# A change to a kernel

A Trainium2 kernel in Tile. Each change is traced through the code before it is run; then its result is given, and at the end why.

## The inputs

From the reference program:

~~~python
D_MODEL = 1024
BATCH = 1
SEQ = 512
DEPTH = 1
D_MIX = D_MODEL
MLA_HEADS = 4
MLA_NOPE = 128
MLA_ROPE = 64
MLA_QK = MLA_NOPE + MLA_ROPE
MLA_V = 128
MLA_Q_LORA = 384
MLA_KV_LORA = 256
DIFF_HEADS = 4
DIFF_DQK = 64
DIFF_DV = 2 * DIFF_DQK
IN_MLA = MLA_Q_LORA + MLA_KV_LORA + MLA_ROPE
IN_DIFF_Q = DIFF_HEADS * 2 * DIFF_DQK
IN_DIFF_V = DIFF_HEADS * DIFF_DV
IN_COLS = IN_MLA + 2 * IN_DIFF_Q + IN_DIFF_V
ROPE_THETA = 10000.0
Q_BLOCK = 128
RMS_EPS = 1e-6
PEER_HEADS = 8
PEER_NKEYS = 128
PEER_EXPERTS = PEER_NKEYS * PEER_NKEYS
PEER_DK_HALF = 128
PEER_TOPK = 16
PEER_CHUNK = 128
ADA_INIT = 0.2
DEPTH_2 = 2
N_A_LAYERS = DEPTH_2 // 2
N_B_LAYERS = DEPTH_2 - N_A_LAYERS
EPS = 1e-6
EXPAND = 2
CONV_D = EXPAND * D_MODEL
CONV_WIDTH = 3
N_HEADS = 16
HEAD_DIM = D_MODEL // N_HEADS
N_KV_GROUPS = 4
HEADS_PER_GROUP = N_HEADS // N_KV_GROUPS
ATTN_D = N_HEADS * HEAD_DIM
KV_D = N_KV_GROUPS * HEAD_DIM
N_BRANCH = 3
N_KV_STREAMS = 6
ROT_DIM = HEAD_DIM // 4
CMP_BLOCK = 32
def setup_inputs(seed=0):
    out = dict(first_inputs(seed))
    for name, value in second_inputs(seed + 1).items():
        if name != "x":
            out[name + "_2"] = value
    return out
def setup_inputs(seed=0):
    import zlib
    import numpy as np
    out = dict(_drawn_inputs(seed))
    spreads = {}
    factors = {'norm1_g': 8.0,
     'mla_q_lat_g': 8.0,
     'mla_w_q_up': 3.76,
     'mla_kv_lat_g': 8.0,
     'mla_q_g': 8.0,
     'mla_k_g': 8.0,
     'diff_q_g': 8.0,
     'diff_k_g': 8.0,
     'diff_lq1': 62.761,
     'diff_lk1': 6.235,
     'diff_lq2': 5.731,
     'diff_lk2': 2.947,
     'diff_subln_g': 8.0,
     'norm2_g': 8.0,
     'a_norm_2': 5.342,
     'kv_norm_2': 64.0,
     'cmp_pos_k_2': 58.207,
     'cmp_pos_v_2': 30.624,
     'b_norm_2': 64.0,
     'final_norm_2': 29.814}
    for name, (base, spread) in spreads.items():
        noise = np.random.default_rng([zlib.crc32(name.encode()), seed]).standard_normal(out[name].shape)
        drawn = base * np.exp(spread * noise) if base else spread * noise
        out[name] = __import__('jax').numpy.asarray(drawn.astype(out[name].dtype))
    for name, factor in factors.items():
        out[name] = (out[name] * factor).astype(out[name].dtype)
    return out
~~~

## The kernel

This version passes the check below. Parts that the changes do not touch are left out, as marked.

~~~python
import math
from contextlib import ExitStack
import numpy as np
import concourse.bass as bass
import concourse.tile as tile
from concourse import mybir
from concourse._compat import with_exitstack
F32 = mybir.dt.float32
F32R = mybir.dt.float32r
BF = mybir.dt.bfloat16
I32 = mybir.dt.int32
U32 = mybir.dt.uint32
AF = mybir.ActivationFunctionType
OP = mybir.AluOpType
AX = mybir.AxisListType
PSUM = bass.MemoryType.PSUM
DRAM = bass.MemoryType.DRAM
P = 128
S = 512
NT = S // P
D = 1024
KD = D // P
EPS = 1e-6
# ... lines 24 to 29 stand in the diff
GU = 1.6
VB = 8
NGA = 2
A4 = 1.2
NR = ()
QB = (3, 0, 2, 1)
SB = 4
PB = 2
OB = 2
TR = ()
A5 = 1.2
# ... lines 41 to 50 left out
ALL = slice(0, S)
HALVES = (slice(0, HALF), slice(HALF, S))
class Ctx:
    LOAD_AHEAD = 2
    SPLIT_AHEAD = 1
    def __init__(self, tc, a):
# ... lines 57 to 59 left out
        self.raw, self.hl = {}, {}
        self.bg, self.bg2 = [], []
        self.vpool = None
        self.rate2 = 0
        self.norm = self.behind = None
        self.credit = self.credit2 = 0
    def add_unit(self, key, srcs, n, split=True, shape=None):
        self.pos[key] = len(self.units)
        self.units.append((key, srcs, n, split))
    def _load(self, i):
        key, src, n, split = self.units[i]
        if self.vpool is not None and key[0] == "V":
# ... lines 72 to 75 left out
        if len(src.shape) == 3:
            view = view.rearrange("p (a b) -> p a b", a=src.shape[1])
        self.nc.sync.dma_start(view, src)
        self.raw[i] = t
    def _split(self, i):
        key, src, n, split = self.units[i]
        if not split:
            return
        r = self.raw.pop(i)
        hi = self.wpool.tile([P, 1024], F32R, name="whi", bufs=self.SPLIT_AHEAD + 2)
        lo = self.wpool.tile([P, 1024], F32R, name="wlo", bufs=self.SPLIT_AHEAD + 2)
        self.nc.scalar.activation(hi[:, :n], r[:, :n], AF.Copy)
        self.last = self.nc.vector.tensor_tensor(lo[:, :n], r[:, :n], hi[:, :n].bitcast(F32), op=OP.subtract)
        if self.behind is not None:
# ... lines 90 to 110 left out
    def later(self, gen):
        self.bg.append(gen)
# ... lines 113 to 129 left out
    def drain2(self):
        while self.bg2:
            self.credit2 = self._work(self.bg2, 1.0)
# ... lines 133 to 137 left out
    def drain_to(self, n):
        while len(self.bg) > n:
            self.credit = self._work(self.bg, 1.0)
    def drain(self):
        while self.bg:
            self.credit = self._work(self.bg, 1.0)
# ... lines 144 to 155 left out
    def gemm_halves(self, jobs, act, done=None, after=None):
        jobs = [(o, [(self.get(key), k0) for key, k0 in us]) for o, us in jobs]
# ... lines 158 to 168 left out
    def gemm_t(self, keys, outs, act, N, pump=3.0):
# ... lines 170 to 178 left out
    def halves(self, hi, lo, src, eng=None):
        self.nc.scalar.activation(hi, src, AF.Copy)
        self.nc.vector.tensor_tensor(lo, src, hi.bitcast(F32), op=OP.subtract)
    def rstd(self, ssq, n, out):
        self.nc.scalar.activation(out, ssq, AF.Sqrt, bias=self.eps, scale=1.0 / n)
        self.nc.vector.reciprocal(out, out)
class Modulation:
# ... lines 186 to 198 left out
    def later(self, j, room, ps):
        c, nc, acc = self.c, self.c.nc, room()
        for k in range(KD):
            w = c.wpool.tile([P, 1024], F32, name="wraw", bufs=c.LOAD_AHEAD + 2)
            nc.sync.dma_start(w, c.a["ada_w"][k * P:(k + 1) * P, j * D:(j + 1) * D])
            yield 0.0
            self.add(acc, w, k)
            yield 1.2
        for b in range(KD):
            nc.tensor.matmul(ps[:, b:b + 1], acc[:, b * P:(b + 1) * P], c.ones[:, 0:1], start=True, stop=True)
        o = slice(8 * j, 8 * j + 8)
        nc.vector.tensor_tensor(self.mod[:, o], ps, self.b[:, o], op=OP.add)
        yield 0.1
def bcast(ap, n):
    return bass.AP(tensor=ap.tensor, offset=ap.offset, ap=[[0, n]] + list(ap.ap))
def load_consts(c, ctx):
# ... lines 215 to 222 left out
    c.identb = cp.tile([P, P], BF, name="identb")
    nc.vector.tensor_copy(c.identb, c.ident)
    c.maskb = cp.tile([P, P], BF, name="maskb")
    nc.gpsimd.memset(c.maskb, 0.0)
    nc.gpsimd.affine_select(c.maskb, c.maskb, pattern=[[-1, P]], compare_op=OP.is_ge, fill=NEG,
                            base=0, channel_multiplier=1)
class Norm:
    def __init__(self, c, psp, x, ps="ps", bufs=None):
        self.c, self.x = c, x
        self.bank = lambda: psp.tile([P, S], F32, name=ps, bufs=bufs)
        self.scope = ExitStack()
        c.ctx.push(self.scope)
        self.pool = self.scope.enter_context(c.tc.tile_pool(name="norm", bufs=1, side="right"))
        self.acc = self.pool.tile([P, S], F32, name="acc")
        self.r = self.pool.tile([P, S], F32, name="r")
        self.rows = slice(0, P)
        root = self.pool.tile([P, 1], F32, name="root")
        c.nc.scalar.activation(root, c.eps, AF.Sqrt)
    def square(self, k, ts, first=False):
        nc = self.c.nc
        for t in range(ts.start, ts.stop, HALF):
            a, x = self.acc[:, t:t + HALF], self.x[:, k, t:t + HALF]
            if first:
                nc.scalar.activation(a, x, AF.Square)
            else:
                sq = self.pool.tile([P, HALF], F32, name="sq", bufs=2)
                nc.scalar.activation(sq, x, AF.Square)
                nc.vector.tensor_tensor(a, a, sq, op=OP.add)
    def finish(self, ts):
        nc, pool = self.c.nc, self.pool
        for t in range(ts.start, ts.stop, HALF):
# ... lines 254 to 259 left out
            nc.scalar.activation(y, pb[:, HALF:HALF + n], AF.Sqrt, bias=self.c.eps, scale=1.0 / D)
            nc.vector.tensor_scalar(v, pb[:, HALF:HALF + n], 1.0 / D, EPS, op0=OP.mult, op1=OP.add)
            nc.vector.reciprocal(y, y)
# ... lines 263 to 266 left out
            nc.vector.tensor_tensor(d, self.c.ident[:, None, :].to_broadcast([P, n, P]),
                                    y[:, :, None].to_broadcast([P, n, P]), op=OP.mult)
            nc.tensor.matmul(pb[:, :HALF], self.c.ones, d.rearrange("p t n -> p (t n)"), start=True, stop=True)
            nc.scalar.activation(self.r[:, t:t + HALF], pb[:, :HALF], AF.Copy)
        return self
    def whole(self):
        nc, row = self.c.nc, self.bank()
        for k in range(KD):
            sq = self.pool.tile([P, S], F32, name="sqs", bufs=2)
            nc.scalar.activation(sq, self.x[:, k, :], AF.Square)
            nc.tensor.matmul(row[0:1, :], self.c.ones[:, 0:1], sq, start=k == 0, stop=k == KD - 1)
        self.rows = slice(0, 1)
        nc.scalar.activation(self.acc[0:1, :], row[0:1, :], AF.Copy)
        return self.finish(ALL)
    def scale(self, k, ts, g, sh, act):
        c, nc = self.c, self.c.nc
        t1 = self.pool.tile([P, S], F32, name="nt", bufs=2)[:, :ts.stop - ts.start]
        nc.vector.scalar_tensor_tensor(t1, self.x[:, k, ts], g[:, k:k + 1], self.r[:, ts], op0=OP.mult, op1=OP.mult)
        hi, lo = act[0][:, k, ts], act[1][:, k, ts]
        if sh is None:
            c.halves(hi, lo, t1)
        else:
            nc.scalar.activation(hi, t1, AF.Identity, bias=sh[:, k:k + 1])
            c.last = nc.vector.scalar_tensor_tensor(lo, t1, sh[:, k:k + 1], hi.bitcast(F32), op0=OP.add, op1=OP.subtract)
    def apply(self, g, sh, act):
# ... lines 292 to 307 stand in the diff
        for s in range(len(stages) - 1, -1, -1):
            j = step - s
            if 0 <= j < n:
                st[j] = stages[s](j, st.get(j))
        if bg:
# ... lines 313 to 320 stand in the diff
        g1n = pool.tile([P, KD], F32, name="g1n")
        nc.gpsimd.dma_start(g1n, a["norm1_g"])
        modps = psm.tile([P, 48], F32, name="modps")
        act = (pool.tile([P, KD, S], F32R, name="act_hi"), pool.tile([P, KD, S], F32R, name="act_lo"))
        norm = Norm(c, psp, xres).whole()
        first = pool.tile([P, NT, S], F32, name="vM").rearrange("p (h j) n -> p h j n", h=2)
        two = [pool.tile([P, NT, 768], F32, name="raw", bufs=2).rearrange("p t n -> p (t n)") for _ in range(2)]
        ring = [t[:, i * D:(i + 1) * D] for i in range(3) for t in two]
        for n in ("qT", "kT"):
            t = pool.tile([P, 4, S], F32, name=n).rearrange("p t n -> p (t n)")
            ring += [t[:, :D], t[:, D:]]
        ge = pool.tile([P, KD], F32, name="ge")
        both = lambda t: t[:, 0:2 * KD].rearrange("p (j b) -> p j b", j=2)
        for hf in range(2):
            for k in range(KD):
                w = ring[(hf * KD + k) % len(ring)].rearrange("p (j n) -> p j n", j=2)
                src = a["ada_w"][k * P:(k + 1) * P, 0:2 * D].rearrange("p (j n) -> p j n", j=2)
                ada_dma = nc.sync.dma_start(w, src[:, :, hf * S:(hf + 1) * S])
                op = ada.add(first[:, hf], w, k)
                if hf == 0 and k == SP0:
                    c.behind = op
                if hf == 1 and k == SP1:
                    c.in_turn(op, c.last)
            for k in range(4 * hf, 4 * hf + 4):
                if k % 2 == 0:
                    for b in (k, k + 1):
                        for j in range(2):
                            nc.tensor.matmul(modps[:, j * KD + b:j * KD + b + 1],
                                             first[:, hf, j, (b % 4) * P:(b % 4 + 1) * P], c.ones[:, 0:1], start=True,
                                             stop=True)
                    two_ = slice(k, k + 2)
                    nc.vector.tensor_tensor(both(mod)[:, :, two_], both(modps)[:, :, two_], both(ada.b)[:, :, two_],
# ... lines 353 to 355 left out
                if hf and k == 4:
                    c.behind = op
                norm.scale(k, ALL, ge, mod, act)
            if hf == 0:
                last = c.last
                c.ahead(("w_in", 2, 0))
# ... lines 362 to 374 left out
        g_mq = gload("mla_q_g", 192)
# ... lines 376 to 381 left out
        scope.close()
        norm.scope.close()
        pool1 = scope.enter_context(tc.tile_pool(name="pa1", bufs=1))
        SC_M, SC_D = 192.0 ** -0.5, 64.0 ** -0.5
        table(nc.vector.tensor_scalar(g_mq, g_mq, SC_M, None, op0=OP.mult))
        table(nc.vector.tensor_scalar(g_dq, g_dq, SC_D, None, op0=OP.mult))
        table(nc.vector.tensor_scalar(g_sub, g_sub, 1.0 - LAMBDA_INIT, None, op0=OP.mult))
        table(nc.vector.tensor_tensor(g_mq[:, :128], g_mq[:, :128], g_mk[:, :128], op=OP.mult))
        def rope_tab(name, g):
            t = pool.tile([P, 2, NT, 64], F32, name="rt_" + name)
            for hf in range(2):
                o = slice(hf * 32, hf * 32 + 32)
                q = slice(32 - hf * 32, 64 - hf * 32)
                gb = g[:, None, o].to_broadcast([P, NT, 32])
                go = g[:, None, q].to_broadcast([P, NT, 32])
                table(nc.vector.tensor_tensor(t[:, 0, :, o], rope[:, :, 0:32], gb, op=OP.mult))
                if hf == 0:
# ... lines 399 to 403 left out
        rt_mq = rope_tab("mq", g_mq[:, 128:192])
        rt_mk = rope_tab("mk", g_mk[:, 128:192])
        rt_dq = rope_tab("dq", g_dq)
        rt_dk = rope_tab("dk", g_dk)
        def rotate(dsts, x, tab, tb, G):
            t1 = pool.tile([P, S], F32, name="rot1", bufs=1)
            t2 = pool.tile([P, S], F32, name="rot2", bufs=1)
            out, tmp = [t[:, :G * 64].rearrange("p (g d) -> p g d", g=G) for t in (t1, t2)]
            cosb = tab[:, 0, tb, None, :].to_broadcast([P, G, 64])
            nc.vector.tensor_tensor(out, x, cosb, op=OP.mult)
            for hf in range(2):
                o = slice(hf * 32, hf * 32 + 32)
                q = slice(32 - hf * 32, 64 - hf * 32)
                nc.vector.tensor_tensor(tmp[:, :, o], x[:, :, q],
                                        tab[:, 1, tb, None, o].to_broadcast([P, G, 32]), op=OP.mult)
            for dst in dsts:
                nc.vector.tensor_tensor(dst, out, tmp, op=OP.add)
        def vt(name, keys, N, act_in):
            outs = [psp.tile([P, S], F32, name="ps") for _ in range(NT)]
            c.gemm_t(keys, [o[:, :N] for o in outs], act_in, N)
            return outs
        def evac(dst, outs, N):
            for tb in range(NT):
                if tb in EV:
# ... lines 428 to 437 stand in the diff
                put(b0, n, pt)
        latT = {}
        def lat(name, raw, N, g, nb):
            ssq = pool.tile([P, NT], F32, name="ssq" + name)
            junk = pool.tile([P, 768], F32, name="nsq", bufs=2)
            for tb in range(NT):
                nc.scalar.activation(junk[:, :N], raw[:, tb, :N], AF.Square, accum_out=ssq[:, tb:tb + 1])
            yield 1.5
            rs = pool.tile([P, NT], F32, name="rs" + name)
            c.rstd(ssq, N, rs)
            yield 1.5
            hi = pool1.tile([P, nb, S], F32R, name=name + "T_hi")
            lo = pool1.tile([P, nb, S], F32R, name=name + "T_lo")
            latT[name] = (hi, lo)
            for tb in range(NT):
                nc.vector.scalar_tensor_tensor(raw[:, tb, :N], raw[:, tb, :N], rs[:, tb:tb + 1], g,
                                               op0=OP.mult, op1=OP.mult)
                if tb % 2:
                    yield 1.5
            def src(i):
                b, tb = divmod(i, NT)
                return raw[:, tb, b * P:(b + 1) * P]
            def put(b0, n, pt):
                c.halves(hi[:, b0 // NT, :], lo[:, b0 // NT, :], pt)
            for b in range(nb):
                transposes(lambda i: src(b * NT + i), NT, lambda b0, n, pt: put(b * NT, n, pt))
                yield 1.5
        dT = {}
        qkT = {}
        def heads64(raw, ssq, rs, G, n0=0):
            junk = pool.tile([P, 768], F32, name="nsq", bufs=2)
            for tb in range(NT):
                nc.scalar.activation(junk[:, :G * 64], raw[:, tb, n0:n0 + G * 64], AF.Square)
                nc.vector.tensor_reduce(ssq[:, tb, :], junk[:, :G * 64].rearrange("p (g d) -> p g d", g=G),
                                        axis=AX.X, op=OP.add)
                if tb % 2:
                    yield 1.5
            c.rstd(ssq.rearrange("p a b -> p (a b)"), 64, rs.rearrange("p a b -> p (a b)"))
        def rot_heads(raw, rs, G, tab, n0=0, dst=None):
            for tb in range(NT):
                xv = raw[:, tb, n0:n0 + G * 64].rearrange("p (g d) -> p g d", g=G)
                nc.vector.tensor_tensor(xv, xv, rs[:, tb, :, None].to_broadcast([P, G, 64]), op=OP.mult)
                rotate([xv] if dst is None else dst(tb), xv, tab, tb, G)
                yield 1.5
        def diff_qk(name, raw, tab):
            ssq = pool.tile([P, NT, 8], F32, name="ssqd", bufs=2)
            rs = pool.tile([P, NT, 8], F32, name="rsd", bufs=2)
            yield from heads64(raw, ssq, rs, 8)
            yield 1.5
            dst = pool.tile([P, 4, S], F32, name="qT" if name == "dq" else "kT")
            dT[name] = dst
            yield from rot_heads(raw, rs, 8, tab)
            for h in range(4):
                transposes(lambda i: raw[:, i, h * P:(h + 1) * P], NT,
# ... lines 492 to 497 stand in the diff
        outs = project(2, 512)
        c.behind = None
        evac(raw_dq[:, :, :512], outs, 512)
        for j in (2, 3, 4):
            c.later2(ada.later(j, lambda: pool.tile([P, D], F32, name="adacc", bufs=1), modps[:, 16 + 8 * (j - 2):24 + 8 * (j - 2)]))
        c.rate2 = A4
        c.later(diff_qk("dq", raw_dq, rt_dq))
        raw_dk = pool.tile([P, NT, 768], F32, name="raw", bufs=2)
        outs = project(3, 512)
        evac(raw_dk[:, :, :512], outs, 512)
        c.later(diff_qk("dk", raw_dk, rt_dk))
        outs = project(0, 384)
        c.drain_to(1)
        raw_q = pool.tile([P, NT, 768], F32, name="raw", bufs=2)
        evac(raw_q[:, :, :384], outs, 384)
        c.later(lat("q", raw_q, 384, gq_lat, 3))
        raw_kv = pool1.tile([P, NT, 320], F32, name="rawkv")
        outs = project(1, 320)
        evac(raw_kv, outs, 320)
        c.later(lat("kv", raw_kv, 256, gkv_lat, 2))
        kpeT = pool.tile([P, S], F32, name="kpeT")
        def kpe():
            ssq = pool.tile([P, NT, 1], F32, name="ssqp")
            rs = pool.tile([P, NT, 1], F32, name="rsp")
            yield from heads64(raw_kv, ssq, rs, 1, 256)
            yield 1.5
            kp2 = pool1.tile([P, NT, 2, 64], F32, name="kp2")
            yield from rot_heads(raw_kv, rs, 1, rt_mk, 256, lambda tb: [kp2[:, tb, i:i + 1, :] for i in range(2)])
            transposes(lambda i: kp2[:, i, :, :].rearrange("p a b -> p (a b)"), NT,
# ... lines 527 to 548 stand in the diff
        dump("vm", vm)
        lam = pool.tile([P, 4], F32, name="lam")
        junk = pool.tile([P, 64], F32, name="lj")
        for i in range(2):
            nc.vector.scalar_tensor_tensor(junk, lqk[:, 2 * i, :], 1.0, lqk[:, 2 * i + 1, :], op0=OP.mult,
                                           op1=OP.mult, accum_out=lam[:, i:i + 1])
# ... lines 555 to 637 stand in the diff
        c.drain()
        dump("od", od)
        qT = pool.tile([P, 4, S], F32, name="qT")
        kT = pool.tile([P, 4, S], F32, name="kT")
        for h in range(4):
            transposes(lambda i: raw_mq[:, i, h * 192:h * 192 + 128], NT,
                       lambda b0, n, pt: nc.scalar.activation(qT[:, h, :], pt, AF.Copy))
# ... lines 645 to 650 stand in the diff
        dump("mqT", qT)
        dump("mkT", kT)
        dump("kpeT", kpeT)
# ... lines 654 to 660 stand in the diff
            nc.tensor.matmul(s_[:, qb * P:n], c.identb, c.maskb, start=False, stop=True)
# ... lines 662 to 678 stand in the diff
        for h in range(4):
            for qb in range(NT):
                nc.vector.scalar_tensor_tensor(od[:, qb, h, :], od[:, qb, h, :], rso[:, qb * 4 + h:qb * 4 + h + 1],
                                               g_sub, op0=OP.mult, op1=OP.mult)
            transposes(lambda i: od[:, i, h, :], NT,
# ... lines 684 to 689 stand in the diff
                                           op1=OP.add)
            norm.square(m, ts, m == 0)
        outs = {}
        for m in range(KD):
            outs[m] = psp.tile([P, S], F32, name="ps")
            if m >= KD - 2:
                continue
            c.gemm_w(("w_out", m), outs[m], mixed)
            add(m, outs[m], ALL)
            c.pump2(A2)
        c.gemm_halves([(outs[m], [(("w_out", m), 0)]) for m in (6, 7)], mixed, lambda j, o, ts: add(6 + j, o, ts), norm.finish)
        c.drain2()
        c.rate2 = 0
        dump("x1", xres)
def units_a(c):
# ... lines 705 to 720 stand in the diff
NCAND = 50
LOWEST = -3.0e38
def phase_peer(c, xres, xscope, mod, dump):
    tc, nc, a = c.tc, c.nc, c.a
    stack = ExitStack()
    dram = stack.enter_context(tc.tile_pool(name="spill", bufs=1, space=DRAM))
    NC_ = ND // 32
    Gd = dram.tile([NC_, P, P * 32], F32, name="Gd")
    Ad = [dram.tile([P, 4 * ND], F32, name=f"Ad{g}") for g in range(32)]
    xd = dram.tile([P, KD, S], F32, name="xd")
    nc.gpsimd.dma_start(xd, xres)
    gpool = stack.enter_context(tc.tile_pool(name="pg", bufs=1))
    with tc.tile_pool(name="pe", bufs=1) as pool, ExitStack() as psc, \
            ExitStack() as vscope, ExitStack() as sscope, ExitStack() as rscope:
        psp = psc.enter_context(tc.tile_pool(name="pse", bufs=1, space=PSUM))
# ... lines 736 to 745 left out
        with tc.tile_pool(name="pe0", bufs=1) as pool0:
# ... lines 747 to 750 left out
            first = [psp.tile([P, S], F32, name="mm", bufs=3) for _ in range(2)]
            c.gemm_halves([(o, [(("peer_q", hp), 0)]) for hp, o in enumerate(first)], act)
            for hf in range(2):
                pt = psp.tile([P, S], F32, name="tp", bufs=1)
                for k in range(4):
                    kk = 4 * hf + k
# ... lines 757 to 759 left out
                    nc.tensor.transpose(pt[:, k * P:(k + 1) * P], hs, c.ident)
                nc.scalar.activation(hG[:, hf * S:(hf + 1) * S], pt, AF.Copy)
        norm.scope.close()
        xscope.close()
        dump("h2", act)
        pool = spool = sscope.enter_context(tc.tile_pool(name="pe1", bufs=1))
        rpool = rscope.enter_context(tc.tile_pool(name="pr", bufs=1, side="right"))
# ... lines 767 to 771 left out
        def top16(vals, idx, src, width, tmp):
            nc.vector.max(vals[:, 0:8], src)
            nc.vector.max_index(idx[:, 0:8], vals[:, 0:8], src)
            nc.vector.match_replace(tmp, vals[:, 0:8], src, LOWEST)
            nc.vector.max(vals[:, 8:16], tmp)
            nc.vector.max_index(idx[:, 8:16], vals[:, 8:16], tmp)
        def keys16(hp, s_):
# ... lines 779 to 782 left out
        def select(tb):
# ... lines 784 to 818 left out
            sm = pool.tile([P, 8], F32, name="gss", bufs=1)
# ... lines 820 to 848 left out
            pt = psp.tile([P, S], F32, name="tp", bufs=1)
# ... lines 850 to 887 left out
        def gather():
# ... lines 889 to 893 left out
            for h in range(8):
                sl = slice(16 * h, 16 * h + 16)
                for j in range(16 * h, 16 * h + 16):
                    u = rows(a["peer_u_rows"], j, "ug", 3)
                    junk = gpool.tile([P, D], BF, name="gjunk", bufs=1)
                    c.in_turn(nc.vector.scalar_tensor_tensor(junk, u, 1.0, hG, op0=OP.mult, op1=OP.mult,
                                                             accum_out=aG[:, j:j + 1]))
# ... lines 901 to 911 left out
        def scores(hp):
            def f(qT):
# ... lines 914 to 917 left out
                s_ = pool.tile([P, S], F32, name="s_", bufs=2)
# ... lines 919 to 937 left out
        for tb in (3, 0, 1, 2):
# ... lines 939 to 942 left out
        for grp in range(32):
            ga = gpool.tile([P, 4, ND], F32, name="ga", bufs=NGA)
            for j in range(4):
                if not sel_left and vpool is None:
                    sscope.close()
                    vpool = vscope.enter_context(tc.tile_pool(name="pv", bufs=1))
# ... lines 949 to 956 left out
        c.drain()
        if vpool is None:
            sscope.close()
            vpool = vscope.enter_context(tc.tile_pool(name="pv", bufs=1))
        rscope.close()
        psc.close()
        psp = psc.enter_context(tc.tile_pool(name="psv", bufs=1, space=PSUM))
# ... lines 964 to 990 left out
        with tc.tile_pool(name="pvr", bufs=1, side="right") as c.vpool:
            weight(0)
            for i in range(P):
# ... lines 994 to 1004 left out
                else:
                    c.drain2()
# ... lines 1007 to 1018 left out
        def turn(m):
            nc.tensor.transpose(y[m][:, ND:S], yG[:, m * P:(m + 1) * P], c.ident)
            add(m, HALVES[1])
# ... lines 1022 to 1038 left out
def phase_conv(c, xres, dump):
    tc, nc, a = c.tc, c.nc, c.a
    with tc.tile_pool(name="cv", bufs=1) as pool, tc.tile_pool(name="psc", bufs=8, space=PSUM) as psp:
# ... lines 1042 to 1052 left out
            norm.bank = lambda: psp.tile([P, S], F32, name="ps")
# ... lines 1054 to 1059 left out
            o = psp.tile([P, S], F32, name="ps")
# ... lines 1061 to 1067 left out
        pair = [psp.tile([P, S], F32, name="ps") for _ in range(2)]
# ... lines 1069 to 1089 left out
            o = psp.tile([P, S], F32, name="ps")
# ... lines 1091 to 1105 left out
def phase_nsa(c, xres, xscope, out, dump):
    tc, nc, a = c.tc, c.nc, c.a
    SCALE = 64.0 ** -0.5
    with tc.tile_pool(name="ns", bufs=1) as pool, ExitStack() as scope0, ExitStack() as scope:
# ... lines 1110 to 1133 left out
        psp = scope.enter_context(tc.tile_pool(name="psn", bufs=8, space=PSUM))
        p1 = scope.enter_context(tc.tile_pool(name="ns1", bufs=1))
# ... lines 1136 to 1138 left out
            o = psp.tile([P, S], F32, name="ps")
# ... lines 1140 to 1143 left out
        for kv in range(2):
# ... lines 1145 to 1150 left out
        for kv in range(2):
            cS[kv] = p1.tile([P, 4, S], F32, name="cS", bufs=2)
            if kv == 0:
                os = [psp.tile([P, S], F32, name="ps") for _ in range(2)]
# ... lines 1155 to 1164 left out
            sw = psp.tile([P, S], F32, name="ps")
# ... lines 1166 to 1172 left out
        def put_k(br, m, o):
            _, kr = rope_d(o, 1.0)
# ... lines 1175 to 1188 left out
        for kv in range(2):
            w2, pos = small[kv]
            acc = p1.tile([P, 256], F32, name="pacc")
            hps = [psp.tile([P, S], F32, name="ps") for _ in range(2)]
# ... lines 1193 to 1205 left out
            bps = psp.tile([P, S], F32, name="ps")
            for jb in range(2):
                nc.tensor.matmul(bps[:, jb:jb + 1], acc[:, jb * P:(jb + 1) * P], c.ones[:, 0:1], start=True, stop=True)
            bias = p1.tile([P, 2], F32, name="cbias")
# ... lines 1210 to 1217 left out
                kp = psp.tile([P, S], F32, name="ps")
# ... lines 1219 to 1224 left out
                vp = psp.tile([P, S], F32, name="ps")
# ... lines 1226 to 1234 left out
        outs = [psp.tile([P, S], F32, name="ps") for _ in range(NT)]
        c.gemm_t([(("w_kv_v", u), 2 * u, 2) for u in range(4)], outs, act, S)
        put_k(*prev)
        for tb in range(NT):
# ... lines 1239 to 1246 left out
        psp = scope.enter_context(tc.tile_pool(name="psq", bufs=8, space=PSUM))
        qscope = ExitStack()
        Qpool = qscope.enter_context(tc.tile_pool(name="nsq", bufs=1, side="right"))
# ... lines 1250 to 1252 left out
        p1 = scope.enter_context(tc.tile_pool(name="ns2", bufs=1))
# ... lines 1254 to 1256 left out
        gt = psp.tile([P, S], F32, name="ps")
        for tb in range(NT):
# ... lines 1259 to 1261 left out
        def put_q(m, o):
# ... lines 1263 to 1268 left out
            s_ = psp.tile([P, S], F32, name="ps")
# ... lines 1270 to 1275 left out
            mx = p1.tile([P, 8], F32, name="cmx", bufs=2)
# ... lines 1277 to 1280 left out
            sm = p1.tile([P, 8], F32, name="csm", bufs=2)
# ... lines 1282 to 1289 left out
        def turn_c(m, e):
            pt = psp.tile([P, S], F32, name="ps")
# ... lines 1292 to 1314 left out
        with tc.tile_pool(name="psx", bufs=1, space=PSUM) as psp, tc.tile_pool(name="nsx", bufs=1) as p1:
# ... lines 1316 to 1318 left out
        psp = scope.enter_context(tc.tile_pool(name="psz", bufs=8, space=PSUM))
        p1 = scope.enter_context(tc.tile_pool(name="ns3", bufs=1))
# ... lines 1321 to 1333 left out
        outs = {}
        for m in range(KD):
            outs[m] = psp.tile([P, S], F32, name="ps")
# ... lines 1337 to 1341 left out
def attend(c, pool, psp, Q, Khi, Klo, V, vbd, pcT, gates, sz, Y):
    nc = c.nc
    jobs = [(m, qb, i) for m in range(KD) for qb in QB for i in range(2)]
    O = {}
    def both(pl, name, n, bufs):
        if 2 * n <= S:
            t = pl.tile([P, S], F32, name=name, bufs=bufs)
            return [t[:, :n], t[:, n:2 * n]], t[:, :2 * n]
        return [pl.tile([P, S], F32, name=name, bufs=bufs)[:, :n] for _ in range(2)], None
    def f_s(j, st):
        m, qb, i = jobs[j]
        h, g, n = 2 * m + i, m // 2, (qb + 1) * P
        ss, one = both(psp, "s", n, SB)
# ... lines 1355 to 1360 left out
    def f_p(j, st):
        m, qb, i = jobs[j]
        h, n = 2 * m + i, (qb + 1) * P
        ss, one = st
        mx = pool.tile([P, 2], F32, name="amx", bufs=4)
        sm = pool.tile([P, 2], F32, name="asm", bufs=4)
# ... lines 1367 to 1371 left out
        p, _ = both(pool, "aP", n, 4)
# ... lines 1373 to 1382 left out
    def f_t(j, p):
        m, qb, i = jobs[j]
        n = (qb + 1) * P
        pts, one = both(psp, "pt", n, PB)
# ... lines 1387 to 1390 left out
        for br, (dst, src) in enumerate(zip(ws, pts) if one is None else [(w1, one)]):
# ... lines 1392 to 1396 left out
    def f_o(j, ws):
        m, qb, i = jobs[j]
        g = m // 2
        t = slice(qb * P, (qb + 1) * P)
        if i == 0 and qb == QB[0]:
            O[m] = psp.tile([P, S], F32, name="o", bufs=OB)
# ... lines 1403 to 1466 left out
def _layout(i):
# ... lines 1468 to 1497 left out
    kv = i["w_kv_2"].reshape(D, 6, 256)
# ... lines 1499 to 1549 left out
~~~

## The check

Each version is built for the chip and then run in the instruction-level simulator with its race detector on. The run must end, and the outputs must be finite and agree with the reference within bounds. A version can fail by a data race, a semaphore race, a deadlock, NaN or inf, wrong values, a read of memory that it has not written, or a refusal by the build. The simulator fills memory that was never written with NaN and refuses most reads of bytes that still belong to an earlier tile. Tile gives a tile its slot at its first write; tiles of one tag take their slots in the order in which the code first writes them, while other ready work may be reordered; a deadlock over slots is found when the kernel is built.

## Change 1, to the kernel above

~~~diff
--- before.py
+++ after.py
@@ -24,6 +24,11 @@
 NEG = -1e30
 ND = 384
 SP0 = 4
+SA = 4
+PA = 2
+OA = 2
+A6 = 1.2
+QA = (0, 1, 2, 3)
 SP1 = 2
 PRIO = 0
 ACT_HOT = 3
@@ -292,16 +297,6 @@
         for ts in HALVES:
             for k in range(KD):
                 self.scale(k, ts, g, sh, act)
-def attn_softmax(c, pool, s, n, sums=None):
-    nc = c.nc
-    mx = pool.tile([P, 1], F32, name="amx", bufs=4)
-    nc.vector.tensor_reduce(mx, s, axis=AX.X, op=OP.max, negate=True)
-    p = pool.tile([P, S], F32, name="aP", bufs=4)
-    sm = pool.tile([P, 1], F32, name="asm", bufs=4)
-    nc.scalar.activation(p[:, :n], s, AF.Exp, bias=mx, scale=1.0, accum_out=sm)
-    rs = pool.tile([P, 1], F32, name="ars", bufs=8)
-    nc.vector.reciprocal(rs, sm)
-    return p, rs, sm
 def pipeline(n, stages, bg=None):
     st = {}
     for step in range(n + len(stages) - 1):
@@ -313,8 +308,9 @@
             bg()
 def phase_a(c, xres, mod, dump):
     tc, nc, a = c.tc, c.nc, c.a
-    with tc.tile_pool(name="pa", bufs=1) as pool, tc.tile_pool(name="psa", bufs=7, space=PSUM) as psp, \
-            tc.tile_pool(name="psm", bufs=1, space=PSUM) as psm, ExitStack() as scope:
+    with tc.tile_pool(name="pa", bufs=1) as pool, ExitStack() as scope, ExitStack() as pscope:
+        psp = pscope.enter_context(tc.tile_pool(name="psa", bufs=7, space=PSUM))
+        psm = pscope.enter_context(tc.tile_pool(name="psm", bufs=1, space=PSUM))
         ada = c.ada = Modulation(c, mod)
         for k in range(0, KD, 2):
             nc.sync.dma_start(xres[:, k:k + 2, :], a["xT"][:, k:k + 2, :])
@@ -428,10 +424,11 @@
                     nc.vector.tensor_copy(dst[:, tb, :], outs[tb][:, :N])
                 else:
                     nc.scalar.activation(dst[:, tb, :], outs[tb][:, :N], AF.Copy)
+        psx = None
         def transposes(src, nblk, put):
             for b0 in range(0, nblk, 4):
                 n = min(4, nblk - b0)
-                pt = psp.tile([P, S], F32, name="ps")
+                pt = psp.tile([P, S], F32, name="ps") if psx is None else psx.tile([P, S], F32, name="s", bufs=SA)
                 for b in range(n):
                     s_ = src(b0 + b)
                     nc.tensor.transpose(pt[:, b * P:(b + 1) * P], s_, c.ident)
@@ -492,6 +489,36 @@
                            lambda b0, n, pt: nc.scalar.activation(dst[:, h, :], pt, AF.Copy))
                 if h % 2:
                     yield 1.5
+        def mla_qk(raw_mq, raw_mk):
+            qpe = raw_mk[:, :, 512:768]
+            ssq = pool.tile([P, NT, 8], F32, name="ssqd", bufs=2)
+            rs = pool.tile([P, NT, 8], F32, name="rsd", bufs=2)
+            ssp = pool.tile([P, NT, 4], F32, name="ssqe")
+            rsp = pool.tile([P, NT, 4], F32, name="rse")
+            for tb in range(NT):
+                for src, o in ((raw_mq, 0), (raw_mk, 4)):
+                    j1 = pool.tile([P, 768], F32, name="nsq", bufs=2)
+                    n = 768 if o == 0 else 512
+                    nc.scalar.activation(j1[:, :n], src[:, tb, :n], AF.Square)
+                    w = n // 4
+                    jv = j1[:, :n].rearrange("p (h d) -> p h d", h=4)
+                    nc.vector.tensor_reduce(ssq[:, tb, o:o + 4], jv[:, :, 0:128], axis=AX.X, op=OP.add)
+                    if o == 0:
+                        nc.vector.tensor_reduce(ssp[:, tb, :], jv[:, :, 128:192], axis=AX.X, op=OP.add)
+                yield 1.5
+            c.rstd(ssq.rearrange("p a b -> p (a b)"), 128, rs.rearrange("p a b -> p (a b)"))
+            c.rstd(ssp.rearrange("p a b -> p (a b)"), 64, rsp.rearrange("p a b -> p (a b)"))
+            yield 1.5
+            for tb in range(NT):
+                for h in range(4):
+                    v = raw_mq[:, tb, h * 192:h * 192 + 128]
+                    nc.vector.scalar_tensor_tensor(v, v, rs[:, tb, h:h + 1], g_mq[:, :128], op0=OP.mult, op1=OP.mult)
+                    v = raw_mk[:, tb, h * P:(h + 1) * P]
+                    nc.scalar.activation(v, v, AF.Copy, scale=rs[:, tb, 4 + h:5 + h])
+                xv = raw_mq[:, tb, :].rearrange("p (h d) -> p h d", h=4)[:, :, 128:192]
+                nc.vector.tensor_tensor(xv, xv, rsp[:, tb, :, None].to_broadcast([P, 4, 64]), op=OP.mult)
+                rotate([qpe[:, tb, :].rearrange("p (h d) -> p h d", h=4)], xv, rt_mq, tb, 4)
+                yield 1.5
         def project(g, n):
             return vt("", [(("w_in", g, u), 2 * u, 2) for u in range(4)], n, act)
         raw_dq = pool.tile([P, NT, 768], F32, name="raw", bufs=2)
@@ -527,22 +554,24 @@
                        lambda b0, n, pt: nc.scalar.activation(kpeT, pt, AF.Copy))
             yield 1.5
         c.later(kpe())
+        c.rate2 = A5
+        c.drain_to(2)
+        raw_mq = pool.tile([P, NT, 768], F32, name="raw", bufs=2)
+        for hf in range(2):
+            outs = vt("q_up", [(("q_up", hf, 0), 0, 2), (("q_up", hf, 1), 2, 1)], 384, latT["q"])
+            evac(raw_mq[:, :, hf * 384:(hf + 1) * 384], outs, 384)
+        c.drain_to(1)
+        raw_mk = pool.tile([P, NT, 768], F32, name="raw", bufs=2)
+        outs = vt("kv_up_k", [(("kv_up", 0), 0, 2)], 512, latT["kv"])
+        evac(raw_mk[:, :, :512], outs, 512)
+        c.later(mla_qk(raw_mq, raw_mk))
+        vm = pool.tile([P, NT, S], F32, name="vM")
+        outs = vt("kv_up_v", [(("kv_up", 1), 0, 2)], 512, latT["kv"])
+        evac(vm, outs, 512)
+        c.rate2 = A6
         outs = project(4, 512)
         vd = pool.tile([P, NT, S], F32, name="vT")
         evac(vd, outs, 512)
-        c.rate2 = A5
-        raw_mq = pool.tile([P, NT, 768], F32, name="raw", bufs=2)
-        for hf in range(2):
-            outs = vt("q_up", [(("q_up", hf, 0), 0, 2), (("q_up", hf, 1), 2, 1)], 384, latT["q"])
-            if hf == 0:
-                c.drain()
-            evac(raw_mq[:, :, hf * 384:(hf + 1) * 384], outs, 384)
-        raw_mk = pool.tile([P, NT, 768], F32, name="raw", bufs=2)
-        outs = vt("kv_up_k", [(("kv_up", 0), 0, 2)], 512, latT["kv"])
-        evac(raw_mk[:, :, :512], outs, 512)
-        vm = pool.tile([P, NT, S], F32, name="vM")
-        outs = vt("kv_up_v", [(("kv_up", 1), 0, 2)], 512, latT["kv"])
-        evac(vm, outs, 512)
         dump("dqT", dT["dq"])
         dump("dkT", dT["dk"])
         dump("vd", vd)
@@ -555,83 +584,61 @@
         nc.scalar.activation(lam[:, 0:2], lam[:, 0:2], AF.Exp)
         nc.vector.scalar_tensor_tensor(lam[:, 2:3], lam[:, 1:2], -LAMBDA_INIT, lam[:, 0:1], op0=OP.add,
                                        op1=OP.subtract)
-        qpe = raw_mk[:, :, 512:768]
-        def mla_qk():
-            ssq = pool.tile([P, NT, 8], F32, name="ssqd", bufs=2)
-            rs = pool.tile([P, NT, 8], F32, name="rsd", bufs=2)
-            ssp = pool.tile([P, NT, 4], F32, name="ssqe")
-            rsp = pool.tile([P, NT, 4], F32, name="rse")
-            for tb in range(NT):
-                for src, o in ((raw_mq, 0), (raw_mk, 4)):
-                    j1 = pool.tile([P, 768], F32, name="nsq", bufs=2)
-                    n = 768 if o == 0 else 512
-                    nc.scalar.activation(j1[:, :n], src[:, tb, :n], AF.Square)
-                    w = n // 4
-                    jv = j1[:, :n].rearrange("p (h d) -> p h d", h=4)
-                    nc.vector.tensor_reduce(ssq[:, tb, o:o + 4], jv[:, :, 0:128], axis=AX.X, op=OP.add)
-                    if o == 0:
-                        nc.vector.tensor_reduce(ssp[:, tb, :], jv[:, :, 128:192], axis=AX.X, op=OP.add)
-                yield 1.5
-            c.rstd(ssq.rearrange("p a b -> p (a b)"), 128, rs.rearrange("p a b -> p (a b)"))
-            c.rstd(ssp.rearrange("p a b -> p (a b)"), 64, rsp.rearrange("p a b -> p (a b)"))
-            yield 1.5
-            for tb in range(NT):
-                for h in range(4):
-                    v = raw_mq[:, tb, h * 192:h * 192 + 128]
-                    nc.vector.scalar_tensor_tensor(v, v, rs[:, tb, h:h + 1], g_mq[:, :128], op0=OP.mult, op1=OP.mult)
-                    v = raw_mk[:, tb, h * P:(h + 1) * P]
-                    nc.scalar.activation(v, v, AF.Copy, scale=rs[:, tb, 4 + h:5 + h])
-                xv = raw_mq[:, tb, :].rearrange("p (h d) -> p h d", h=4)[:, :, 128:192]
-                nc.vector.tensor_tensor(xv, xv, rsp[:, tb, :, None].to_broadcast([P, 4, 64]), op=OP.mult)
-                rotate([qpe[:, tb, :].rearrange("p (h d) -> p h d", h=4)], xv, rt_mq, tb, 4)
-                yield 1.5
-        c.later(mla_qk())
         scope.close()
         def bg():
             c.pump(A1)
             c.pump2(A3)
         pool2 = scope.enter_context(tc.tile_pool(name="pa2", bufs=1))
         mixed = (pool.tile([P, KD, S], F32R, name="act_hi"), pool.tile([P, KD, S], F32R, name="act_lo"))
+        c.drain2()
+        pscope.close()
+        psx = pscope.enter_context(tc.tile_pool(name="psat", bufs=1, space=PSUM))
         od = pool2.tile([P, NT, 4, P], F32, name="od")
         ssqo = pool.tile([P, NT * 4], F32, name="ssqo")
-        jobs = [(h, qb) for h in range(4) for qb in range(NT)]
+        jobs = [(h, qb) for h in range(4) for qb in QA]
+        O = {}
         def d_s(j, st):
             h, qb = jobs[j]
             n = (qb + 1) * P
-            ss = []
+            ss = [psx.tile([P, S], F32, name="s", bufs=SA)[:, :n] for _ in range(2)]
             for i in range(2):
-                s_ = psp.tile([P, S], F32, name="ps")
                 r_ = slice(i * 64, i * 64 + 64)
-                nc.tensor.matmul(s_[:, :n], dT["dq"][r_, h, qb * P:n], dT["dk"][r_, h, :n], start=True, stop=False)
-                nc.tensor.matmul(s_[:, qb * P:n], c.identb, c.maskb, start=False, stop=True)
-                ss.append(s_)
+                nc.tensor.matmul(ss[i], dT["dq"][r_, h, qb * P:n], dT["dk"][r_, h, :n], start=True, stop=False)
+                nc.tensor.matmul(ss[i][:, qb * P:n], c.identb, c.maskb, start=False, stop=True)
             return ss
         r1_of = {}
         def d_p(j, ss):
-            h, qb = jobs[j]
-            n = (qb + 1) * P
-            (p1, r1, s1), (p2, r2, s2) = [attn_softmax(c, pool2, s_[:, :n], n) for s_ in ss]
-            nc.vector.tensor_scalar(r2, r2, lam[:, 2:3], s1, op0=OP.mult, op1=OP.mult)
-            nc.vector.scalar_tensor_tensor(p1[:, :n], p2[:, :n], r2, p1[:, :n], op0=OP.mult, op1=OP.add)
-            r1_of[j] = r1
+            n = (jobs[j][1] + 1) * P
+            mx = pool2.tile([P, 2], F32, name="amx", bufs=4)
+            sm = pool2.tile([P, 2], F32, name="asm", bufs=4)
+            rs = pool2.tile([P, 2], F32, name="ars", bufs=8)
+            p1, p2 = [pool2.tile([P, S], F32, name="aP", bufs=4)[:, :n] for _ in range(2)]
+            for p, s_, i in ((p1, ss[0], 0), (p2, ss[1], 1)):
+                nc.vector.tensor_reduce(mx[:, i:i + 1], s_, axis=AX.X, op=OP.max, negate=True)
+                nc.scalar.activation(p, s_, AF.Exp, bias=mx[:, i:i + 1], scale=1.0, accum_out=sm[:, i:i + 1])
+            nc.vector.reciprocal(rs, sm)
+            nc.vector.tensor_scalar(rs[:, 1:2], rs[:, 1:2], lam[:, 2:3], sm[:, 0:1], op0=OP.mult, op1=OP.mult)
+            nc.vector.scalar_tensor_tensor(p1, p2, rs[:, 1:2], p1, op0=OP.mult, op1=OP.add)
+            r1_of[j] = rs[:, 0:1]
             return p1
-        def turn(p, qb):
-            n = (qb + 1) * P
-            pt = psp.tile([P, S], F32, name="ps")
-            for b in range(qb + 1):
+        def d_t(j, p):
+            n = (jobs[j][1] + 1) * P
+            pt = psx.tile([P, S], F32, name="pt", bufs=PA)
+            for b in range(n // P):
                 nc.tensor.transpose(pt[:, b * P:(b + 1) * P], p[:, b * P:(b + 1) * P], c.ident)
             w = pool2.tile([P, S], F32, name="aT", bufs=3)
             nc.scalar.activation(w[:, :n], pt[:, :n], AF.Copy)
             return w
-        def d_t(j, p):
-            return turn(p, jobs[j][1])
+        def o_of(h, qb):
+            if qb == QA[0]:
+                O[h] = psx.tile([P, S], F32, name="o", bufs=OA)
+            return O[h][:, qb * P:(qb + 1) * P]
         def d_o(j, w):
             h, qb = jobs[j]
-            o = psp.tile([P, S], F32, name="ps")
+            o = o_of(h, qb)
             for b in range(qb + 1):
-                nc.tensor.matmul(o[:, :P], w[:, b * P:(b + 1) * P], vd[:, b, h * P:(h + 1) * P], start=b == 0,
-                                 stop=b == qb)
-            nc.scalar.activation(od[:, qb, h, :], o[:, :P], AF.Copy, scale=r1_of[j])
+                nc.tensor.matmul(o, w[:, b * P:(b + 1) * P], vd[:, b, h * P:(h + 1) * P], start=b == 0, stop=b == qb)
+            nc.scalar.activation(od[:, qb, h, :], o, AF.Copy, scale=r1_of[j])
             jk = pool2.tile([P, P], F32, name="oj", bufs=2)
             nc.scalar.activation(jk, od[:, qb, h, :], AF.Square, accum_out=ssqo[:, qb * 4 + h:qb * 4 + h + 1])
         pipeline(len(jobs), [d_s, d_p, d_t, d_o], bg)
@@ -645,6 +652,7 @@
             transposes(lambda i: raw_mk[:, i, h * P:(h + 1) * P], NT,
                        lambda b0, n, pt: nc.vector.tensor_copy(kT[:, h, :], pt))
         qpT = pool2.tile([P, 2, S], F32, name="qpT")
+        qpe = raw_mk[:, :, 512:768]
         for h in range(2):
             transposes(lambda i: qpe[:, i, h * P:(h + 1) * P], NT,
                        lambda b0, n, pt: nc.scalar.activation(qpT[:, h, :], pt, AF.Copy))
@@ -654,7 +662,7 @@
         def m_s(j, st):
             h, qb = jobs[j]
             n = (qb + 1) * P
-            s_ = psp.tile([P, S], F32, name="ps")
+            s_ = psx.tile([P, S], F32, name="s", bufs=SA)
             nc.tensor.matmul(s_[:, :n], qT[:, h, qb * P:n], kT[:, h, :n], start=True, stop=False)
             r_ = slice(h % 2 * 64, h % 2 * 64 + 64)
             nc.tensor.matmul(s_[:, :n], qpT[r_, h // 2, qb * P:n], kpeT[r_, :n], start=False, stop=False)
@@ -662,17 +670,21 @@
             return s_
         def m_p(j, s_):
             n = (jobs[j][1] + 1) * P
-            p, r_, _ = attn_softmax(c, pool2, s_[:, :n], n)
-            nc.scalar.activation(p[:, :n], p[:, :n], AF.Copy, scale=r_)
+            mx = pool2.tile([P, 2], F32, name="amx", bufs=4)[:, 0:1]
+            sm = pool2.tile([P, 2], F32, name="asm", bufs=4)[:, 0:1]
+            nc.vector.tensor_reduce(mx, s_[:, :n], axis=AX.X, op=OP.max, negate=True)
+            p = pool2.tile([P, S], F32, name="aP", bufs=4)
+            nc.scalar.activation(p[:, :n], s_[:, :n], AF.Exp, bias=mx, scale=1.0, accum_out=sm)
+            nc.vector.reciprocal(sm, sm)
+            nc.vector.tensor_scalar(p[:, :n], p[:, :n], sm, None, op0=OP.mult)
             return p
         def m_o(j, w):
             h, qb = jobs[j]
-            o = psp.tile([P, S], F32, name="ps")
+            o = o_of(h, qb)
             for b in range(qb + 1):
-                nc.tensor.matmul(o[:, :P], vm[:, b, h * P:(h + 1) * P], w[:, b * P:(b + 1) * P], start=b == 0,
-                                 stop=b == qb)
-            t = slice(qb * P, (qb + 1) * P)
-            c.halves(mixed[0][:, h, t], mixed[1][:, h, t], o[:, :P])
+                nc.tensor.matmul(o, vm[:, b, h * P:(h + 1) * P], w[:, b * P:(b + 1) * P], start=b == 0, stop=b == qb)
+            if qb == QA[-1]:
+                c.halves(mixed[0][:, h, :], mixed[1][:, h, :], O[h])
         pipeline(len(jobs), [m_s, m_p, d_t, m_o], bg)
         rso = pool.tile([P, NT * 4], F32, name="rso")
         c.rstd(ssqo, 128, rso)
@@ -684,6 +696,8 @@
                        lambda b0, n, pt: c.halves(mixed[0][:, 4 + h, :], mixed[1][:, 4 + h, :], pt))
         dump("mixed", mixed)
         scope.close()
+        pscope.close()
+        psp = pscope.enter_context(tc.tile_pool(name="psao", bufs=8, space=PSUM))
         c.norm = norm = Norm(c, psp, xres)
         def add(m, o, ts):
             nc.vector.scalar_tensor_tensor(xres[:, m, ts], o[:, ts], mod[:, 16 + m:17 + m], xres[:, m, ts], op0=OP.mult,
@@ -705,16 +719,19 @@
     a = c.a
     w = a["w_in"].rearrange("(k p) n -> p k n", p=P)
     cols = [(0, 384), (384, 320), (704, 512), (1216, 512), (1728, 512)]
-    for g in (2, 3, 0, 1, 4):
+    def w_in(g):
         c0, n = cols[g]
         for u in range(4):
             c.add_unit(("w_in", g, u), w[:, 2 * u:2 * u + 2, c0:c0 + n], 2 * n)
+    for g in (2, 3, 0, 1):
+        w_in(g)
     q = a["mla_w_q_up"].rearrange("(k p) n -> p k n", p=P)
     for hf in range(2):
         c.add_unit(("q_up", hf, 0), q[:, 0:2, hf * 384:(hf + 1) * 384], 768)
         c.add_unit(("q_up", hf, 1), q[:, 2:3, hf * 384:(hf + 1) * 384], 384)
     for i in range(2):
         c.add_unit(("kv_up", i), a["kv_up"][i], 1024)
+    w_in(4)
     for m in range(KD):
         c.add_unit(("w_out", m), a["w_out"][m], 1024)
 CAND = [(0, 1, 16, 0), (1, 2, 8, 16), (2, 3, 5, 24), (3, 4, 4, 29), (4, 5, 3, 33), (5, 8, 2, 36), (8, 16, 1, 42)]
~~~

### Trace

1. The diff, hunk by hunk.
 - Constants SA=4, PA=2, OA=2, A6, QA=(0,1,2,3).
 - `attn_softmax` is removed.
 - PSUM pools psa (7) and psm (1) move into `pscope`.
 - `transposes` takes tag "ps", or tag "s" of `psx` once that is set.
 - `mla_qk` moves up and takes its two raw tiles as arguments.
 - q_up, kv_up and vm now precede `project(4)`; `c.drain()` becomes `drain_to(2)` and `drain_to(1)`.
 - `drain2`, `pscope.close()` and pool psat come before attention.
 - `d_s`, `d_p`, `d_t`, `d_o`, `m_s`, `m_p`, `m_o` use tags s, pt, o; statistics become [P, 2] tiles.
 - psat closes and psao (8) opens before `Norm`.
 - `units_a` moves w_in group 4 behind kv_up.

2. Unit order. The units are now w_in 2, 3, 0, 1, then q_up (0,0), (0,1), (1,0), (1,1), kv_up 0 and 1, w_in 4, w_out. The calls are `project(2)`, `(3)`, `(0)`, `(1)`, q_up for hf 0 and 1, `kv_up_k`, `kv_up_v`, `project(4)`, `gemm_w(("w_out", m)...)`. The two sequences are identical, so a weight slot is never asked for out of order.

3. Tag "raw", bufs=2. The sequence is two early tiles, raw_dq, raw_dk, raw_q, raw_mq, raw_mk. raw_mq takes raw_dk's slot. Can diff_qk("dk") still be pending? Generators are queued dq, dk, lat q, lat kv, kpe, and `drain_to(2)` leaves at most the last two if the list is worked from its head. That head order is what the earlier `drain_to(1)` before raw_q needs as well, since raw_q replaces raw_dq while dk may remain. So dk and lat q are complete, `latT["q"]` exists and is written before the q_up product. raw_mk takes raw_q's slot, whose last user is lat q, also complete. Then `drain_to(1)` completes lat kv before `latT["kv"]` is read.

4. Can kpe outlive pool1? It uses raw_kv and `kp2 = pool1.tile(...)`, and `scope.close()` no longer has a full drain ahead of it. Its yields: heads64 gives two, then one, rot_heads four, and a last one: eight of 1.5, 12.0 in all. After `drain_to(1)` the products are kv_up_k (one key), kv_up_v (one key) and project(4) (four keys), with `pump=3.0` as default. The body of `gemm_t` and of `_work` is left out; at one pump per key this gives 3 + 3 + 12 = 18, above 12, and the four q_up keys have already given 12 to lat kv (six yields, 9.0) and its successor. The kpe generator therefore ends before project(4) does, on the printed numbers. mla_qk, behind it, allocates only from `pool`, so it may cross the close.

5. mla_qk as writer and reader. It is queued after both evacs, so raw_mq[:, :, 0:768] and raw_mk[:, :, 0:512] have writers. It writes columns 512:768 through `rotate`, and the later outer `qpe = raw_mk[:, :, 512:768]` is read after `c.drain()`. Tags ssqd and rsd take their third tiles after dq and dk have finished. The scaled g_mq and rt_mq are produced earlier. Nothing is read before its write.

6. act_hi and act_lo. `mixed` reuses them with bufs=1. The last reader of `act` is project(4), traced before the first write of `mixed` in m_o. vm under vM and vd under vT are separate tags, so swapping them changes no slot.

7. PSUM scopes. Could a pending generator still hold modps? `c.drain2()` runs every `ada.later` to its end, including the add that moves `ps` into mod, before `pscope.close()`. pump2 then finds an empty list. `transposes` reads `psx` when called, so the closure sees the new pool. Banks: [P, S] F32 is 2048 bytes, one bank; 4 + 2 + 2 = 8. psao has 8 after psat closes, and its users are outs and `Norm`'s bank.

8. Tag s. Job 0 takes slots 0, 1; job 1 slots 2, 3; job 2 slots 0, 1. `pipeline` runs stages from last to first, so at step 2 d_t(0), d_p(1), then d_s(2): d_p(0) read slots 0 and 1 at step 1. Job 15 takes slots 2, 3, freed by d_p(13) at step 14. Each job opens its two groups in two banks, and the mask matmul adds on columns that the first one has set.

9. d_p. aP has 4 slots, 2 per job. Job 2's pair at step 3 replaces job 0's, whose transpose was traced at step 2. mx columns 0 and 1 and sm columns 0 and 1 are all written before `reciprocal(rs, sm)`. The second factor becomes lam[2]·s1/s2, and d_o multiplies by 1/s1, giving p1/s1 + lam[2]·p2/s2, the old formula. rs has 8 slots and is needed for three steps.

10. Tag o. QA[0] is 0, so O[h] is allocated at qb=0 and holds four 128-column blocks. Does `start` at qb=1 spoil block 0? The Trainium skill's PSUM page says first_mm clears written bits over the bank, not data, and block 0's group has already ended; each group is contiguous on the PE. While ScalarE reads block 0, the PE may want block 1 in that bank; Tile serializes two engines on one bank of a tile. h=2 reuses h=0's slot after its d_o reads.

11. m_o and m_p. o is [d, t] for block qb, and after QA[-1]=3 all 512 columns are written, so `c.halves(mixed[0][:, h, :], ..., O[h])` reads complete data with token columns in order. m_p writes mx and sm column 0 and reads only that column. `tensor_scalar` with a [P, 1] pointer on SBUF is legal on VectorE. qT and kT are retaken only after all d_s reads were traced.

12. SBUF growth: [P, 1] to [P, 2] F32 is 4 to 8 bytes, inside the same 32-byte padding. No printed line still calls `attn_softmax` or the old `turn(p, qb)`.

13. Forecast: no fault is found. The riskiest access is kpe's use of pool1 near `scope.close()`, closed by the pumps of kv_up and `outs = project(4, 512)`, 18 against 12, with the pump body unprinted. A pass is expected.

Verdict before the run: it passes the check (chance of passing: 84 in 100).

### Result

The version passed the check.

## Why change 1 passed

A near version failed with a data race:

~~~text
PsumBankConflict: PSUM bank conflict (core 0): PE WRITE(s_1591) and the earlier PE WRITE(s_1591) both use PSUM bank 0, partitions 0-31, and nothing orders them: the earlier instruction is PE instruction #711 and engine PE is only synchronized with PE instructions through #710. PSUM collision: two Tensor Engine matmuls from different row tiles (stationary operands at SBUF partitions 0 and 64, tiling mode 64x128) write the same PSUM bank quadrant (partitions 0-127 and 0-127) without ordering. The PE array runs different row tiles of one tiling mode concurrently; on trn2 this is NRT error 1004 (PSUM_COLLISION) at 4 or more fp32 columns per matmul and silently wrong sums at 1-2 columns.
[cut]
~~~

From that version to this one:

~~~diff
--- before.py
+++ after.py
@@ -598,33 +598,22 @@
         jobs = [(h, qb) for h in range(4) for qb in QA]
         O = {}
-        def both(pl, name, n, bufs):
-            if 2 * n <= S:
-                t = pl.tile([P, S], F32, name=name, bufs=bufs)
-                return [t[:, :n], t[:, n:2 * n]], t[:, :2 * n]
-            return [pl.tile([P, S], F32, name=name, bufs=bufs)[:, :n] for _ in range(2)], None
         def d_s(j, st):
             h, qb = jobs[j]
             n = (qb + 1) * P
-            ss, one = both(psx, "s", n, SA)
+            ss = [psx.tile([P, S], F32, name="s", bufs=SA)[:, :n] for _ in range(2)]
             for i in range(2):
                 r_ = slice(i * 64, i * 64 + 64)
                 nc.tensor.matmul(ss[i], dT["dq"][r_, h, qb * P:n], dT["dk"][r_, h, :n], start=True, stop=False)
                 nc.tensor.matmul(ss[i][:, qb * P:n], c.identb, c.maskb, start=False, stop=True)
-            return ss, one
+            return ss
         r1_of = {}
-        def d_p(j, st):
-            h, qb = jobs[j]
-            n = (qb + 1) * P
-            ss, one = st
+        def d_p(j, ss):
+            n = (jobs[j][1] + 1) * P
             mx = pool2.tile([P, 2], F32, name="amx", bufs=4)
             sm = pool2.tile([P, 2], F32, name="asm", bufs=4)
             rs = pool2.tile([P, 2], F32, name="ars", bufs=8)
-            if one is not None:
-                nc.vector.tensor_reduce(mx, one.rearrange("p (b n) -> p b n", b=2), axis=AX.X, op=OP.max, negate=True)
-            else:
-                for i in range(2):
-                    nc.vector.tensor_reduce(mx[:, i:i + 1], ss[i], axis=AX.X, op=OP.max, negate=True)
-            (p1, p2), _ = both(pool2, "aP", n, 4)
+            p1, p2 = [pool2.tile([P, S], F32, name="aP", bufs=4)[:, :n] for _ in range(2)]
             for p, s_, i in ((p1, ss[0], 0), (p2, ss[1], 1)):
+                nc.vector.tensor_reduce(mx[:, i:i + 1], s_, axis=AX.X, op=OP.max, negate=True)
                 nc.scalar.activation(p, s_, AF.Exp, bias=mx[:, i:i + 1], scale=1.0, accum_out=sm[:, i:i + 1])
             nc.vector.reciprocal(rs, sm)
~~~

The riskiest place is `d_s`. Its two score matmuls contract over 64 partitions each, `r_ = slice(i * 64, i * 64 + 64)`, so they sit on row tiles 0 and 64 of the PE array.

The Trainium skill's PSUM page says different row tiles may not write one bank at the same time and that software must keep them apart. Tile gives two TensorE instructions queue order only.

What keeps them apart is `ss = [psx.tile([P, S], F32, name="s", bufs=SA)[:, :n] for _ in range(2)]`. Each [P, S] F32 tile is 2048 bytes per partition, one whole bank, so i=0 and i=1 never share one. The kernel before the change also took a tile per `i`, from `psp`.

The near version's `both` put both halves in one tile when `2 * n <= S`, which is n=128 and n=256 (qb 0 and 1). The message reports stationary operands at partitions 0 and 64, mode 64x128, both writing `s_1591` in bank 0. Those are likely the i=0 and i=1 score matmuls of such a job; the message does not name the source lines. The mask matmul issued between them did not order them for the detector.

`m_s` has one 64-row matmul per tile, so no second row tile meets it there. A slot is reused only after its readers.

On a chip. No chip run of this version is shown, and a pass in the simulator leaves that open.

The trace in hindsight. The forecast was right. Step 8 decided it with "Each job opens its two groups in two banks", but for accumulation's sake: row tiles at partitions 0 and 64 were never named, so the decisive rule was missed. Recounted: kpe 8 yields, 12.0; lat kv 6 yields, 9.0; PSUM 4 + 2 + 2 = 8 banks; job 15 on slots 2 and 3. Step 4 rested on left-out lines, the bodies of `gemm_t` and `_work`, with a guessed pump per key; the pass settles for the simulator that kpe's use of `pool1` does no harm. Step 3 assumed that the generator list is worked from its head.

To carry over. When matmuls of one tiling mode with stationary operands at different start partitions (here 0 and 64) have their outputs moved or packed, check that each row tile writes its own PSUM tile or that a wait or an explicit drain orders them, since neither queue order nor disjoint columns within a bank keeps them apart.
